# A change to a kernel

A Trainium2 kernel in raw Bass. Each change is traced through the code before it is run; then its result is given, and at the end why.

## The inputs

From the reference program:

~~~python
D_MODEL = 1024
BATCH = 1
SEQ = 1024
DEPTH = 1
DEC_BATCH = 1
DEC_SEQ = 64
PAST_LEN = 2048
CHUNK = 64
Q_BLOCK = 128
MIX_WIDTH = D_MODEL
DIFF_WIDTH = MIX_WIDTH // 2
SB_WIDTH = MIX_WIDTH - DIFF_WIDTH
DIFF_HEADS = 4
DIFF_QK_DIM = 64
DIFF_V_DIM = DIFF_WIDTH // DIFF_HEADS
DIFF_QK_WIDTH = DIFF_HEADS * 2 * DIFF_QK_DIM
SB_HEADS = 8
SB_HEAD_DIM = SB_WIDTH // SB_HEADS
IN_WIDTH = 2 * DIFF_QK_WIDTH + DIFF_WIDTH + 3 * SB_WIDTH
D_FF = -(-8 * D_MODEL // (3 * 256)) * 256
RMS_EPS = 1e-6
NEG_INF = -1e30
kernel_name = 'hymba_diff_stickbreak_stream_step'
_drawn_inputs = setup_inputs
def setup_inputs(seed: int = 0) -> dict:
    key = jax.random.key(seed)
    ks = jax.random.split(key, 20)
    f32 = jnp.float32
    nrm = lambda k, shape, scale: jax.random.normal(k, shape, f32) * scale
    return {
        'x_prompt': nrm(ks[0], (BATCH, SEQ, D_MODEL), 1.0),
        'x_sample': nrm(ks[1], (DEC_BATCH, DEC_SEQ, D_MODEL), 1.0),
        'cache_diff_k': nrm(ks[2], (DEPTH, DEC_BATCH, PAST_LEN, DIFF_HEADS, 2 * DIFF_QK_DIM), 1.0),
        'cache_diff_v': nrm(ks[3], (DEPTH, DEC_BATCH, PAST_LEN, DIFF_HEADS, DIFF_V_DIM), 1.0),
        'cache_sb_k': nrm(ks[4], (DEPTH, DEC_BATCH, PAST_LEN, SB_HEADS, SB_HEAD_DIM), 1.0),
        'cache_sb_v': nrm(ks[5], (DEPTH, DEC_BATCH, PAST_LEN, SB_HEADS, SB_HEAD_DIM), 1.0),
        'norm_attn_g': 1.0 + nrm(ks[6], (DEPTH, D_MODEL), 0.02),
        'w_in': nrm(ks[7], (DEPTH, D_MODEL, IN_WIDTH), D_MODEL ** -0.5),
        'lambda_q1': nrm(ks[8], (DEPTH, DIFF_QK_DIM), 0.1),
        'lambda_k1': nrm(ks[9], (DEPTH, DIFF_QK_DIM), 0.1),
        'lambda_q2': nrm(ks[10], (DEPTH, DIFF_QK_DIM), 0.1),
        'lambda_k2': nrm(ks[11], (DEPTH, DIFF_QK_DIM), 0.1),
        'diff_subln_g': 1.0 + nrm(ks[12], (DEPTH, DIFF_V_DIM), 0.02),
        'w_out': nrm(ks[13], (DEPTH, MIX_WIDTH, D_MODEL), MIX_WIDTH ** -0.5),
        'norm_ffn_g': 1.0 + nrm(ks[14], (DEPTH, D_MODEL), 0.02),
        'w_gate': nrm(ks[15], (DEPTH, D_MODEL, D_FF), D_MODEL ** -0.5),
        'w_up': nrm(ks[16], (DEPTH, D_MODEL, D_FF), D_MODEL ** -0.5),
        'w_down': nrm(ks[17], (DEPTH, D_FF, D_MODEL), D_FF ** -0.5),
        'norm_final_g': 1.0 + nrm(ks[18], (D_MODEL,), 0.02),
    }
def setup_inputs(seed=0):
    import zlib
    import numpy as np
    out = dict(_drawn_inputs(seed))
    spreads = {}
    factors = {'norm_attn_g': 2.734,
     'lambda_k1': 8.0,
     'lambda_q2': 8.0,
     'diff_subln_g': 6.046,
     'norm_ffn_g': 4.566,
     'norm_final_g': 8.402,
     'cache_diff_k': 8.0,
     'cache_diff_v': 8.0}
    for name, (base, spread) in spreads.items():
        noise = np.random.default_rng([zlib.crc32(name.encode()), seed]).standard_normal(out[name].shape)
        drawn = base * np.exp(spread * noise) if base else spread * noise
        out[name] = __import__('jax').numpy.asarray(drawn.astype(out[name].dtype))
    for name, factor in factors.items():
        out[name] = (out[name] * factor).astype(out[name].dtype)
    return out
~~~

## The kernel

This version passes the check below. Parts that the changes do not touch are left out, as marked.

~~~python
import itertools
import math
from contextlib import ExitStack
import concourse.bass as bass
from concourse import mybir
F32 = mybir.dt.float32
F32R = mybir.dt.float32r
ALU = mybir.AluOpType
ACT = mybir.ActivationFunctionType
AX = mybir.AxisListType
P = 128
CHUNK = 64
# ... lines 13 to 15 left out
BANK = 512
# ... lines 17 to 25 left out
def rstd_pool(nc, pool, ms, sumsq, rstd, neg_half, width, done, count):
    nc.gpsimd.tensor_scalar(ms, sumsq, 1.0 / width, EPS, ALU.mult, ALU.add).then_inc(done, 1)
    pool.wait_ge(done, 2 * count + 1)
    nc.gpsimd.tensor_tensor(rstd, ms, neg_half, ALU.pow).then_inc(done, 1)
def project(nc, t):
    tiles = token_tiles(t["seq"], t["dec"])
    dec = t["dec"]
    NT, T = len(tiles), t["seq"] + dec
    D = t["x_prompt"].shape[1]
    KD = D // P
    NG = t["w_in"].shape[1] // BANK
    w_in = t["w_in"].rearrange("(k p) n -> p k n", p=P)
    with ExitStack() as ctx:
        def sbuf(name, shape, dtype=F32):
            return ctx.enter_context(nc.sbuf_tensor(name, shape, dtype))
        def psum(name, shape):
            return ctx.enter_context(nc.psum_tensor(name, shape, F32))
        def sem(name):
            return ctx.enter_context(nc.semaphore(name))
        x_sb = sbuf("x_sb", [P, 3, D])
        xn = sbuf("xn", [P, 2, D])
        squares = sbuf("squares", [P, D])
        g_sb = sbuf("g_sb", [P, D])
# ... lines 49 to 51 left out
        nT_hi = sbuf("nT_hi", [P, KD, T + dec], F32R)
        nT_lo = sbuf("nT_lo", [P, KD, T], F32R)
        w_raw = sbuf("w_raw", [P, 2, KD, BANK])
        w_hi, w_lo = ([t["shared"][:, (2 * b + a) * KD * BANK:(2 * b + a + 1) * KD * BANK]
                       .rearrange("p (k n) -> p k n", k=KD) for b in range(2)] for a in range(2))
        out_sb = t["staging"][:, 0:4 * BANK].rearrange("p (s n) -> p s n", n=BANK)
# ... lines 58 to 77 left out
        early = g_sb[:, 0:6 * CHUNK].rearrange("p (j n) -> p j n", n=CHUNK)
# ... lines 79 to 83 left out
        def _(sp):
# ... lines 85 to 89 left out
            for i in range(NT):
# ... lines 91 to 95 left out
                if i == 0:
                    sp.dma_start(g_sb[:], t["norm_attn_g"].partition_broadcast(P)).then_inc(g_loaded, 16)
# ... lines 98 to 109 left out
            for slot, kind in zip(t["raw_order"], "qk"):
                sp.dma_start(t["staging"][:, slot * BANK:(slot + 1) * BANK].rearrange("p (i n) -> p i n", n=P),
# ... lines 112 to 114 left out
        def _(pool):
            def split_w(g):
                for k in range(0, KD, 1 if g else 2):
# ... lines 118 to 120 left out
                    nc.gpsimd.tensor_tensor(w_lo[g % 2][:, k], w_raw[:, g % 2, k],
                                            w_hi[g % 2][:, k].bitcast(F32), ALU.subtract).then_inc(w_lo_done, 1)
# ... lines 123 to 132 left out
        def _(act):
            def square(i):
                n = tiles[i][1]
                act.wait_ge(x_loaded[i % 3], 16 * (i // 3 + 1))
                norm_rows_act(nc, act, x_sb[0:n, i % 3], squares[0:n], sumsq[0:n, i:i + 1], squared, i)
# ... lines 138 to 145 left out
            def evacuate(m):
# ... lines 147 to 150 left out
                nc.scalar.copy(out_sb[0:n, m % 4], ps_proj[0:n, m % 4]).then_inc(evacuated, 1)
# ... lines 152 to 154 left out
            for i in range(NT):
# ... lines 156 to 158 left out
                for j in range(2):
                    q = 2 * i + j
                    act.wait_ge(turned, q + 1)
                    nc.scalar.copy(nT_hi[:, 4 * j:4 * j + 4, t0:t0 + n], ps_turn[:, q % 4, :, 0:n]).then_inc(n_hi, 1)
# ... lines 163 to 170 left out
        def _(dve):
            def split_w(g):
# ... lines 173 to 175 left out
                for k in range(KD):
                    nc.vector.tensor_copy(w_hi[g % 2][:, k], w_raw[:, g % 2, k]).then_inc(w_hi_done, 1)
            def norm(i):
# ... lines 179 to 184 left out
                nc.vector.scalar_tensor_tensor(xn[0:n, i % 2], x_sb[0:n, i % 3], rstd[0:n, i:i + 1], g_sb[0:n],
                                               ALU.mult, ALU.mult).then_inc(normed, 1)
            def split_n(i):
                t0, n = tiles[i]
                for j in range(2):
                    q = 2 * i + j
                    dve.wait_ge(n_hi, q + 1)
                    dst = nT_hi[:, 4 * j:4 * j + 4, T:T + n] if i == NT - 1 else nT_lo[:, 4 * j:4 * j + 4, t0:t0 + n]
                    nc.vector.tensor_tensor(dst, ps_turn[:, q % 4, :, 0:n],
                                            nT_hi[:, 4 * j:4 * j + 4, t0:t0 + n].bitcast(F32),
                                            ALU.subtract).then_inc(n_lo, 1)
            def sum_sample(g):
                m = g * NT + NT - 1
                dve.wait_ge(evacuated, m + 1)
                nc.vector.tensor_tensor(out_sb[0:dec, m % 4], ps_proj[dec:2 * dec, m % 4], out_sb[0:dec, m % 4],
                                        ALU.add).then_inc(summed, 1)
            norm(0)
            for half in range(2):
                dve.wait_ge(w_first_loaded[half], 16)
                for k in range(half * KD // 2, (half + 1) * KD // 2):
                    nc.vector.tensor_copy(w_hi[0][:, k], w_raw[:, 0, k]).then_inc(w_hi_done, 1)
                    if k % 2:
                        dve.wait_ge(w_hi_done, k + 1)
                        nc.vector.tensor_tensor(w_lo[0][:, k], w_raw[:, 0, k], w_hi[0][:, k].bitcast(F32),
                                                ALU.subtract).then_inc(w_lo_first, 1)
# ... lines 210 to 221 left out
            for j in range(2):
                nc.vector.tensor_tensor_reduce(lam_prod[:, j], lambdas[:, 2 * j], lambdas[:, 2 * j + 1],
                                               1.0, 0.0, ALU.mult, ALU.add, t["lam"][:, j:j + 1]).then_inc(t["lam_dve"], 1)
        @block.tensor
        def _(pe):
# ... lines 227 to 238 left out
            def multiply_sample(g):
                m = g * NT + NT - 1
                wide, narrow = ps_proj[:, m % 4], ps_proj[0:dec, m % 4]
                for k in range(KD):
                    both = nT_hi[:, k, T - dec:T + dec]
                    b_hi, b_lo = w_hi[g % 2][:, k], w_lo[g % 2][:, k]
# ... lines 245 to 252 left out
            for g in range(NG):
                for i in range(NT):
# ... lines 255 to 267 left out
                    for k in range(KD):
# ... lines 269 to 273 left out
                        b_hi, b_lo = w_hi[g % 2][:, k], w_lo[g % 2][:, k]
# ... lines 275 to 282 left out
    t0, n = token_tiles(t["seq"], t["dec"])[i]
# ... lines 284 to 290 left out
def attend(nc, t):
    seq, dec, past = t["seq"], t["dec"], t["past"]
    NU, ND, SPU = 8, 4, 5
    NSTEP, SB0 = NU * SPU, ND * SPU
# ... lines 295 to 303 left out
    RAW, RING, ZS, AT, LAG, POS = 6, 4, 4, 4, 2, 5
# ... lines 305 to 325 left out
    def blocks(x):
# ... lines 327 to 331 left out
    def groups(x):
        sizes = (4, 4, 3, 3, 3) if is_sample(x) else (3, 3, 3) if is_diff(x) else (4, 4, 4, 4, 2)
        ends = list(itertools.accumulate(sizes))
        return [blocks(x)[b - a:b] for a, b in zip(sizes, ends)]
# ... lines 336 to 350 left out
    for u in range(NU):
# ... lines 352 to 359 left out
    KD = t["w_out"].shape[0] // P
# ... lines 361 to 400 left out
    with ExitStack() as ctx:
        def sbuf(name, shape, dtype=F32):
            return ctx.enter_context(nc.sbuf_tensor(name, shape, dtype))
        def psum(name, shape):
            return ctx.enter_context(nc.psum_tensor(name, shape, F32))
        def sem(name):
            return ctx.enter_context(nc.semaphore(name))
# ... lines 408 to 420 left out
        raw = t["staging"][:].rearrange("p (s i n) -> p s i n", s=RAW, n=P)
# ... lines 422 to 472 left out
        def _(sp):
# ... lines 474 to 562 left out
            for i in iterations:
# ... lines 564 to 566 left out
                if i % SPU == 1 and 0 <= (i + 4) // SPU < NU:
# ... lines 568 to 570 left out
                if i == NSTEP - 1:
                    sp.wait_ge(wo_lo_done, 2 * KD)
                    sp.wait_ge(prep_turned, PREPS * NU)
                    sp.wait_ge(shifted, VPIECES * (NU - ND))
# ... lines 575 to 580 left out
        def _(pool):
# ... lines 582 to 603 left out
            def split_w_out(n):
# ... lines 605 to 607 left out
                nc.gpsimd.tensor_tensor(t["wo_lo"][part], raw[:, slot_of(raw_of["wout", n])].rearrange("p a b -> p (a b)"),
                                        t["wo_hi"][part].bitcast(F32), ALU.subtract).then_inc(wo_lo_done, 1)
# ... lines 610 to 613 left out
        def _(act):
            nc.scalar.preload_act_table_set("natural_log_exp_and_others")
            def prepare(piece):
# ... lines 617 to 622 left out
                if what == "k":
                    nc.scalar.copy(kT_hi[u % 2][:, place:place + PP], src).then_inc(prep_hi, 1)
# ... lines 625 to 627 left out
                else:
# ... lines 629 to 631 left out
                    nc.scalar.copy(kT_hi[u % 2][:, place:place + dec], src[:, P:P + dec]).then_inc(prep_hi, 1)
# ... lines 633 to 656 left out
            def collect(x, g):
# ... lines 658 to 662 left out
                last = nc.scalar.copy(aT[:, G % AT, 0:f], ps_aT[:, G % 2, 0:f])
                if f < len(bl):
                    m = bl[f][4]
                    last = nc.scalar.copy(aT[0:m, G % AT, f], ps_aT[0:m, G % 2, f])
# ... lines 667 to 709 left out
        def _(dve):
            def prepare(piece):
# ... lines 712 to 715 left out
                if what == "k":
                    nc.vector.tensor_tensor(kT_lo[u % 2][:, place:place + PP], src,
                                            kT_hi[u % 2][:, place:place + PP].bitcast(F32),
                                            ALU.subtract).then_inc(prep_lo, 1)
                elif what == "q":
                    nc.vector.scalar_tensor_tensor(qT_lo[u % 2][:, place:place + PP], src, QSCALE,
                                                   qT_hi[u % 2][:, place:place + PP].bitcast(F32), ALU.mult,
                                                   ALU.subtract).then_inc(prep_lo, 1)
                else:
                    for a in HALVES:
                        part = (slice(a, a + CHUNK), slice(a, a + CHUNK))
                        nc.vector.scalar_tensor_tensor(qS_lo[u % 2][part], src[a:a + CHUNK, 0:dec], QSCALE,
                                                       qS_hi[u % 2][part].bitcast(F32), ALU.mult, ALU.subtract)
                    nc.vector.tensor_tensor(kT_lo[u % 2][:, place:place + dec], src[:, P:P + dec],
                                            kT_hi[u % 2][:, place:place + dec].bitcast(F32),
                                            ALU.subtract).then_inc(prep_lo, 1)
# ... lines 732 to 749 left out
            def read_scores(x, j):
# ... lines 751 to 763 left out
                for h in range(banks(x)):
# ... lines 765 to 775 left out
                    nc.vector.tensor_tensor_reduce(z(x, h * HALF + off + a, m), ps_z[:, (e + h) % RING, 0:m], table,
                                                   1.0, start, ALU.add, ALU.min,
# ... lines 778 to 780 left out
            def combine(x, r):
# ... lines 782 to 799 left out
                nc.vector.scalar_tensor_tensor(z(x, off, n), z(x, HALF + off, n), ratio[:, x % 4, r:r + 1],
                                               z(x, off, n), ALU.mult, ALU.add).then_inc(ready, 1)
# ... lines 802 to 815 left out
            def shift(piece):
# ... lines 817 to 822 left out
                if rows >= P:
                    cur = v[u % 2][:, place:place + rows // P]
                    nc.vector.tensor_tensor(cur, raw[:, slot_of(e)], cur, ALU.subtract).then_inc(shifted, 1)
                else:
                    cur = v[u % 2][0:rows, place]
                    nc.vector.tensor_tensor(cur, raw[0:rows, slot_of(e), 0], cur, ALU.subtract).then_inc(shifted, 1)
            def split_w_out(n):
                k, j = divmod(n, 2)
                e = raw_of["wout", n]
                if n == 0:
                    dve.wait_ge(scored, seg0[SPU * (NU - 1)])
# ... lines 834 to 836 left out
            def negative_lambda():
                dve.wait_ge(lam_act, 1)
                nc.vector.tensor_tensor(lam[:, 4:5], lam[:, 3:4], lam[:, 2:3], ALU.subtract).then_inc(lam_dve, 1)
                dve.wait_ge(lam_dve, 3)
                nc.vector.tensor_scalar(lam[:, 5:6], lam[:, 4:5], -LAM_INIT, None, ALU.add).then_inc(lam_dve, 1)
# ... lines 842 to 884 left out
        def _(pe):
# ... lines 886 to 898 left out
            def prepare(piece):
# ... lines 900 to 902 left out
                bank = bank_of["prep", piece]
                pe.wait_ge(raw_loaded[slot_of(e)], raw_landed[e])
                release(bank)
                ps = ps_z[:, bank % RING]
# ... lines 907 to 958 left out
            def values(G):
# ... lines 960 to 974 left out
                for i, (r, k, h, _, m) in enumerate(groups(x)[g]):
                    w = aT[0:m, G % AT, i]
                    n = parts(x)[r][2]
                    first, final = k == 0, (k + 1) * P >= n
                    val = v[u % 2][0:m, (NB if is_sample(x) else 0) + k]
                    out = ps_o[:, x % 2]
                    if is_diff(x):
                        last = nc.tensor.matmul(out[:, r * P:(r + 1) * P], w, val, start=first, stop=final)
                    elif is_sample(x):
                        for a in HALVES:
                            last = nc.tensor.matmul(out[a:a + CHUNK, 0:dec], val[:, a:a + CHUNK], w[:, a:a + CHUNK],
                                                    start=first, stop=final)
                    else:
                        a = h * CHUNK
                        last = nc.tensor.matmul(out[a:a + CHUNK, r * P:(r + 1) * P], val[:, a:a + CHUNK], w,
                                                start=first, stop=final)
# ... lines 991 to 1010 left out
def mix(nc, t):
    tiles = token_tiles(t["seq"], t["dec"])
    NT = len(tiles)
    D = t["x_prompt"].shape[1]
    KD = D // P
    DW = t["mixed1"].shape[1]
    NH = DW // P
    HK = KD // 2
    wo_hi, wo_lo = t["wo_hi"], t["wo_lo"]
    lam = t["lam"]
    with ExitStack() as ctx:
        def sbuf(name, shape, dtype=F32):
            return ctx.enter_context(nc.sbuf_tensor(name, shape, dtype))
        def psum(name, shape):
            return ctx.enter_context(nc.psum_tensor(name, shape, F32))
        def sem(name):
            return ctx.enter_context(nc.semaphore(name))
# ... lines 1028 to 1036 left out
        g_sb = sbuf("g3", [P, D])
# ... lines 1038 to 1063 left out
        n_out = sem("n_out")
        h_stored = t["h_stored"]
        n_hi, n_lo, sums = t["n_hi"], t["n_lo"], t["sums"]
        raw_n, part_hi, part_lo = t["raw_n"], t["part_hi"], t["part_lo"]
        TH, near = t["half"], t["seq"] - t["half"]
        block = ctx.enter_context(nc.Block())
        @block.sync
        def _(sp):
            def load_h(j):
                m = tiles[j][1]
                if j >= 3:
                    sp.wait_ge(h_stored[j % 3], 16 * (j // 3))
                    sp.wait_ge(normed, j - 2)
                sp.dma_start(h_ring[0:m, j % 3], split_rows(tiles, t["x_prompt"], t["x_sample"], j)) \
                    .then_inc(h_loaded[j], 16)
            sp.dma_start(subln[:], t["diff_subln_g"].partition_broadcast(P)).then_inc(subln_loaded, 16)
            sp.dma_start(g_sb[:], t["norm_ffn_g"].partition_broadcast(P)).then_inc(g_loaded, 16)
            for s in range(4):
                sp.wait_ge(t["o_stored"][s], 32 * len(range(s, 40, 4)))
            for i in range(3):
                load_h(i)
            for i in range(2, NT):
# ... lines 1086 to 1093 stand in the diff
        @block.gpsimd
        def _(pool):
            def head_norm(i):
                n = tiles[i][1]
                pool.wait_ge(combined, 5 * i + 2)
                rstd_pool(nc, pool, head_ms[0:n, i], head_sq[0:n, i], head_rstd[0:n, i],
                          t["neg_half"][0:n, 0:NH], P, head_rstd_done, i)
            def row_norm(i):
                n = tiles[i][1]
                pool.wait_ge(squared, i + 1)
                rstd_pool(nc, pool, ms[0:n, i:i + 1], sumsq[0:n, i:i + 1], rstd[0:n, i:i + 1],
                          t["neg_half"][0:n, 0:1], D, rstd_done, i)
            head_norm(0)
            head_norm(1)
            for i in range(NT + 1):
                if i >= 1:
                    row_norm(i - 1)
                if i + 2 < NT:
                    head_norm(i + 2)
                if i in (6, 7):
                    k = i - 6
                    pool.wait_ge(n_hi, k + 1)
                    nc.gpsimd.tensor_tensor(part_lo[k], raw_n[k][0], part_hi[k].bitcast(F32),
                                            ALU.subtract).then_inc(n_lo, 1)
        @block.scalar
        def _(act):
            def split_m(i):
# ... lines 1121 to 1124 left out
                nc.scalar.copy(mT_hi[:, i % 2, HK:, 0:n], ms_raw[:, i % 2, :, 0:n]).then_inc(m_hi, 1)
                act.wait_ge(turned, i + 1)
                nc.scalar.copy(mT_hi[:, i % 2, 0:HK, 0:n], ps_m[:, i % 2, :, 0:n]).then_inc(m_hi, 1)
            split_m(0)
            for i in range(NT + 1):
                if i + 1 < NT:
                    split_m(i + 1)
                if i >= 1:
# ... lines 1133 to 1139 left out
                    for j in range(2):
                        act.wait_ge(n_turned, 2 * (i - 1) + j + 1)
                        for h, col, a, m in halves_of(t0, n, TH):
                            last = nc.scalar.copy(raw_n[j][h][:, :, col:col + m], ps_n[:, j, :, a:a + m])
                        last.then_inc(n_out, 1)
                    if i == 6:
                        act.wait_ge(n_out, 10)
                        for k in range(2):
                            nc.scalar.copy(part_hi[k], raw_n[k][0]).then_inc(n_hi, 1)
        @block.vector
        def _(dve):
            def combine(i):
# ... lines 1152 to 1154 left out
                squares = squares_m[0:n]
                dve.wait_ge(m_loaded[i % 2], m_landed(i))
                if i == NT - 1:
                    nc.vector.tensor_tensor(d, m1[0:n], d, ALU.add).then_inc(lam_combined, 1)
# ... lines 1159 to 1161 left out
                nc.vector.tensor_tensor(squares, d, d, ALU.mult).then_inc(combined, 1)
                dve.wait_ge(combined, 5 * i + 1)
                nc.vector.tensor_reduce(head_sq[0:n, i], squares.rearrange("p (h v) -> p h v", h=NH),
                                        AX.X, ALU.add).then_inc(combined, 1)
# ... lines 1166 to 1176 left out
            def split_m(i):
# ... lines 1178 to 1180 left out
                nc.vector.tensor_tensor(lo[:, HK:], ms_raw[:, i % 2, :, 0:n],
                                        mT_hi[:, i % 2, HK:, 0:n].bitcast(F32), ALU.subtract).then_inc(m_lo, 1)
                dve.wait_ge(m_hi, 2 * i + 2)
                nc.vector.tensor_tensor(lo[:, 0:HK], ps_m[:, i % 2, :, 0:n],
                                        mT_hi[:, i % 2, 0:HK, 0:n].bitcast(F32), ALU.subtract).then_inc(m_lo, 1)
            def add(i):
                n = tiles[i][1]
                for j in range(2):
# ... lines 1189 to 1191 left out
                    if i == NT - 1:
                        nc.vector.tensor_tensor(hh, ps_h[n:2 * n, m % 4], hh, ALU.add).then_inc(lows_added, 1)
                        dve.wait_ge(lows_added, j + 1)
                    nc.vector.tensor_tensor(hh, ps_h[0:n, m % 4], hh, ALU.add).then_inc(h_added, 1)
            def norm(i):
                n = tiles[i][1]
                dve.wait_ge(rstd_done, 2 * (i + 1))
                nc.vector.scalar_tensor_tensor(xn[0:n], h_ring[0:n, i % 3], rstd[0:n, i:i + 1], g_sb[0:n],
                                               ALU.mult, ALU.mult).then_inc(normed, 1)
            def first_sums():
# ... lines 1202 to 1204 left out
                nc.vector.tensor_tensor(b11, b12, b11, ALU.subtract).then_inc(sums, 1)
            def second_sums():
                dve.wait_ge(sums, 1)
                nc.vector.tensor_tensor(t["spare"][:, :, 0:near], raw_n[1][1][:, :, 0:near], raw_n[0][0][:, :, 0:near],
                                        ALU.subtract).then_inc(sums, 1)
# ... lines 1210 to 1212 left out
            for i in range(NT + 1):
                if i == NT:
                    first_sums()
                if i >= 1:
                    dve.wait_ge(h_loaded[i - 1], 16)
                    add(i - 1)
# ... lines 1219 to 1229 left out
        def _(pe):
            def turn_m(i):
# ... lines 1232 to 1235 left out
                for k in range(HK):
# ... lines 1237 to 1285 left out
def feed(nc, t):
    seq, dec = t["seq"], t["dec"]
    tiles = token_tiles(seq, dec)
    NT, T = len(tiles), seq + dec
    D = t["x_prompt"].shape[1]
    KD = D // P
    HK = KD // 2
    TH = t["half"]
    near = seq - TH
    CW = TH // 2
    WIDTH = HK * TH
    NF = t["w_gate"].shape[1] // P
    NU = NF
    NPROD = 7
    M = NPROD * NU
    RING = 6
    G = NF // 2
    NY = 2 * NT
    AREAS = 7
    with ExitStack() as ctx:
        def sbuf(name, shape, dtype=F32):
            return ctx.enter_context(nc.sbuf_tensor(name, shape, dtype))
        def psum(name, shape):
            return ctx.enter_context(nc.psum_tensor(name, shape, F32))
        def sem(name):
            return ctx.enter_context(nc.semaphore(name))
        staging, shared, blocks, raw_n, spare = t["staging"], t["shared"], t["blocks"], t["raw_n"], t["spare"]
        part_late = sbuf("part_late", [P, 2 * WIDTH], F32R)
        areas = t["areas"] + [part_late[:]]
        part_hi, part_lo = ([x[:, s * WIDTH:(s + 1) * WIDTH].rearrange("p (k n) -> p k n", k=HK) for x in areas]
                            for s in range(2))
        IN_SHARED = (shared.shape[1] - 6 * WIDTH) // (2 * HK * P)
        ring_more = sbuf("ring_more", [P, (RING - IN_SHARED) * 2 * HK * P], F32R)
        def ring_slot(s):
            x, s = (shared[:, 6 * WIDTH:], s) if s < IN_SHARED else (ring_more, s - IN_SHARED)
            return [x[:, (2 * s + a) * HK * P:(2 * s + a + 1) * HK * P].rearrange("p (k n) -> p k n", k=HK)
                    for a in range(2)]
        ring = [ring_slot(s) for s in range(RING)]
        first = sbuf("first", [P, TH])
        s4 = sbuf("s4", [P, HK, P])[:]
        s1, s2 = (staging[:, 2 * D + a * HK * P:2 * D + (a + 1) * HK * P].rearrange("p (k n) -> p k n", k=HK)
                  for a in range(2))
        pair_raw = t["pair_raw"]
        gate = blocks[:, 3 * WIDTH:3 * WIDTH + 4 * TH].rearrange("p (b n) -> p b n", n=TH)
        hidden = blocks[:, 4 * WIDTH:4 * WIDTH + 4 * TH].rearrange("p (b n) -> p b n", n=TH)
        ps = psum("ps_up", [P, 4, 2, BANK])
        ps_y = ps[:].rearrange("p a b n -> p (a b) n")
        def bank(u, s):
            return ps[:, (NPROD * u + s) % 4, :, 0:CW]
# ... lines 1335 to 1343 stand in the diff
            return x[:, hi:hi + T + dec], x[:, lo:lo + T - dec], x[:, w_hi:w_hi + D], x[:, w_lo:w_lo + D]
        sumsq = sbuf("sumsq4", [P, NT])
        ms = sbuf("ms4", [P, NT])
        rstd = sbuf("rstd4", [P, NT])
        n_hi, n_lo, sums = t["n_hi"], t["n_lo"], t["sums"]
        pair_loaded = t["pair_loaded"]
        w_sums = sem("w_sums")
        w_hi_done = sem("w_hi_done4")
        w_lo_done = sem("w_lo_done4")
        multiplied = sem("multiplied4")
        first_done = sem("first_done")
        gate_done = sem("gate_done")
        c11_done = sem("c11_done")
        p165_done = sem("p165_done")
        p16_done = sem("p16_done")
        p167_done = sem("p167_done")
        c22_done = sem("c22_done")
        c21_done = sem("c21_done")
        c12_done = sem("c12_done")
        hidden_done = sem("hidden_done")
        hidden_stored = sem("hidden_stored")
        hT_loaded = sem("hT_loaded")
        wd_loaded = sem("wd_loaded")
        f_hi = sem("f_hi")
        h_lo = sem("h_lo")
        h_lo_s = sem("h_lo_s")
        wd_lo_done = sem("wd_lo_done")
        h_loaded = [sem(f"h_back{i}") for i in range(NT)]
        g_loaded = sem("g_loaded4")
        y_done = sem("y_done")
        y_added = sem("y_added")
        lows_added = sem("lows_added4")
        squared = sem("squared4")
        rstd_done = sem("rstd_done4")
        y_normed = sem("y_normed")
        y_stored = sem("y_stored")
        block = ctx.enter_context(nc.Block())
        def raw_parts(u):
            x = pair_raw[u % 2]
            return x[:, 0:HK, 0:P], x[:, HK:, 0:P], x[:, 0:HK, P:], x[:, HK:, P:]
        def product_source(m):
            u, s = divmod(m, NPROD)
            a11, a12, a21, a22 = raw_parts(u)
            return ((a11, 0), (a12, 0), (s2, 2), (s1, 1), (a21, 3), (a22, 0), (s4, 4))[s]
        def done(u, s):
            return NPROD * u + s + 1
        @block.sync
        def _(sp):
            def load(u):
                if u == 1:
                    sp.wait_ge(n_lo, 3)
                    sp.wait_ge(sums, 6)
                elif u >= 2:
                    sp.wait_ge(w_lo_done, NPROD * (u - 2) + 6)
                    sp.wait_ge(w_sums, 4 * (u - 1))
                load_pair(t, sp, u, pair_raw[u % 2])
            def store_hidden(p):
                sp.wait_ge(hidden_done, p + 1)
                dst = t["hT_dram"].rearrange("(f p) n -> p f n", p=P)[:, 2 * p:2 * p + 2]
                sp.dma_start(dst, hidden.rearrange("p (f b) n -> p f (b n)", f=2)).then_inc(hidden_stored, 16)
# ... lines 1404 to 1414 stand in the diff
            def load_h(i):
                t0, n = tiles[i]
                if i == 0:
                    sp.wait_ge(n_lo, AREAS)
                if i == 4:
                    sp.wait_ge(w_lo_done, M)
                if i == 6:
                    sp.wait_ge(hidden_done, NU // 2)
                if i == 8:
                    sp.wait_ge(hidden_stored, 16 * (NU // 2))
                sp.wait_ge(t["h_stored"][i % 3], 16 * (i // 3 + 1))
                sp.dma_start(h_all[0:n, i], t["h_dram"][t0:t0 + n, :]).then_inc(h_loaded[i], 16)
            load(1)
            for p in range(NU // 2):
                for u in (2 * p + 2, 2 * p + 3):
                    if u < NU:
                        load(u)
                if p == NU // 2 - 1:
                    for i in range(4):
                        load_h(i)
                    load_f(0)
# ... lines 1436 to 1448 stand in the diff
                sp.dma_start(split_rows(tiles, t["y_prompt"], t["y_sample"], i), h_all[0:n, i]) \
                    .then_inc(y_stored, 16)
            sp.wait_ge(y_stored, 16 * NT)
        @block.gpsimd
        def _(pool):
            for m in range(M):
                pool.wait_ge(w_hi_done, m + 1)
                w_hi, w_lo = ring[m % RING]
                nc.gpsimd.tensor_tensor(w_lo, product_source(m)[0], w_hi.bitcast(F32),
                                        ALU.subtract).then_inc(w_lo_done, 1)
# ... lines 1459 to 1467 stand in the diff
            for i in range(NT):
                n = tiles[i][1]
                pool.wait_ge(squared, i + 1)
                rstd_pool(nc, pool, ms[0:n, i:i + 1], sumsq[0:n, i:i + 1], rstd[0:n, i:i + 1],
                          t["neg_half"][0:n, 0:1], D, rstd_done, i)
        @block.scalar
        def _(act):
            def split_w(m):
                u, s = divmod(m, NPROD)
                src, needs = product_source(m)
                act.wait_ge(pair_loaded[u % 2], 16 * (u // 2 + 1))
                if needs:
                    act.wait_ge(w_sums, 4 * u + needs)
                if m == IN_SHARED:
                    for i in range(3):
                        act.wait_ge(t["h_stored"][i], 16 * len(range(i, NT, 3)))
                if m >= RING:
                    act.wait_ge(multiplied, m - RING + 1)
                nc.scalar.copy(ring[m % RING][0], src).then_inc(w_hi_done, 1)
            def split_n(k):
                src = (spare, raw_n[0][0], raw_n[0][1], raw_n[1][0], raw_n[1][1])[k - 2]
                if k < 6:
                    act.wait_ge(sums, (4, 3, 5, 6)[k - 2])
                nc.scalar.copy(part_hi[k], src).then_inc(n_hi, 1)
            def keep_first(u):
                if u >= 1:
                    act.wait_ge(p16_done, u)
                act.wait_ge(multiplied, done(u, 0))
                nc.scalar.copy(two(first[:]), bank(u, 0)).then_inc(first_done, 1)
            def gate_values(u):
                act.wait_ge(c12_done, u + 1)
                nc.scalar.activation(gate, gate, ACT.Silu).then_inc(gate_done, 1)
            def split_f(f):
                hT_hi, _, w_hi, _ = area(f)
                if f < AREAS:
                    act.wait_ge(multiplied, done(NU - 1, f))
# ... lines 1504 to 1510 stand in the diff
            split_w(1)
            split_n(2)
            split_w(2)
            split_n(3)
            split_w(3)
            for n in range(M):
                u, s = divmod(n, NPROD)
                if s == 0:
                    keep_first(u)
                if u == 0 and s in (0, 1, 2):
                    split_n(4 + s)
                if n + RING - 2 < M:
                    split_w(n + RING - 2)
                if s == 1 and u % 2 == 1:
                    gate_values(u - 1)
            for f in range(NF):
                split_f(f)
            act.wait_ge(wd_lo_done, NF)
            for i in range(NT):
                n = tiles[i][1]
                act.wait_ge(y_added, NY * (G - 1) + 2 * (i + 1))
                norm_rows_act(nc, act, h_all[0:n, i], squares[0:n], sumsq[0:n, i:i + 1], squared, i)
        @block.vector
        def _(dve):
            def sum_n(k):
                rest = slice(near, TH)
                b11, b12, b21, b22 = raw_n[0][0], raw_n[0][1], raw_n[1][0], raw_n[1][1]
                if k == 0:
                    nc.vector.tensor_tensor(b11[:, :, rest], b12[:, :, rest], b11[:, :, rest],
                                            ALU.subtract).then_inc(sums, 1)
                elif k == 1:
                    dve.wait_ge(sums, 3)
                    nc.vector.tensor_tensor(spare[:, :, rest], b22[:, :, rest], b11[:, :, rest],
                                            ALU.subtract).then_inc(sums, 1)
                elif k == 2:
                    dve.wait_ge(sums, 3)
                    nc.vector.tensor_tensor(b12, b22, b12, ALU.subtract).then_inc(sums, 1)
                else:
                    dve.wait_ge(n_lo, 2)
                    dve.wait_ge(sums, 4)
                    nc.vector.tensor_tensor(b21, b21, spare, ALU.subtract).then_inc(sums, 1)
            def split_n(k):
                src = (spare, raw_n[0][0], raw_n[0][1], raw_n[1][0], raw_n[1][1])[k - 2]
                dve.wait_ge(n_hi, k + 1)
                nc.vector.tensor_tensor(part_lo[k], src, part_hi[k].bitcast(F32), ALU.subtract).then_inc(n_lo, 1)
            def sum_w(u, k):
                a11, a12, a21, a22 = raw_parts(u)
                if k == 0:
                    dve.wait_ge(pair_loaded[u % 2], 16 * (u // 2 + 1))
                if u and k != 2:
                    dve.wait_ge(w_lo_done, NPROD * (u - 1) + (4, 3, None, 7)[k])
                if k in (1, 3):
                    dve.wait_ge(w_sums, 4 * u + (1 if k == 1 else 2))
                if k == 2:
                    dve.wait_ge(w_sums, 4 * u + 1)
                dst, x, y, op = ((s1, a21, a22, ALU.add), (s2, s1, a11, ALU.subtract),
                                 (a21, a11, a21, ALU.subtract), (s4, a12, s2, ALU.subtract))[k]
                nc.vector.tensor_tensor(dst, x, y, op).then_inc(w_sums, 1)
            def out(u):
                return hidden if u % 2 else gate
            def sum_12(u):
                dve.wait_ge(multiplied, done(u, 1))
                dve.wait_ge(first_done, u + 1)
                if u == 0:
                    dve.wait_ge(n_lo, 4)
                if u == 1:
                    dve.wait_ge(n_lo, 5)
                if u % 2 == 0 and u >= 2:
                    dve.wait_ge(hidden_done, u // 2)
                if u % 2 == 1 and u >= 3:
                    dve.wait_ge(hidden_stored, 16 * (u // 2))
                nc.vector.tensor_tensor(two(out(u)[:, 0]), bank(u, 1), two(first[:]), ALU.add).then_inc(c11_done, 1)
            def sum_16(u):
                dve.wait_ge(multiplied, done(u, 2))
                nc.vector.tensor_tensor(two(out(u)[:, 1]), bank(u, 2), two(first[:]), ALU.add).then_inc(p16_done, 1)
            def sum_167(u):
                dve.wait_ge(multiplied, done(u, 4))
                dve.wait_ge(p16_done, u + 1)
                nc.vector.tensor_tensor(two(out(u)[:, 2]), bank(u, 4), two(out(u)[:, 1]),
                                        ALU.add).then_inc(p167_done, 1)
            def sum_165(u):
                c12 = two(out(u)[:, 1])
                nc.vector.tensor_tensor(c12, bank(u, 3), c12, ALU.add).then_inc(p165_done, 1)
            def sum_1675(u):
                dve.wait_ge(p167_done, u + 1)
                nc.vector.tensor_tensor(two(out(u)[:, 3]), bank(u, 3), two(out(u)[:, 2]),
                                        ALU.add).then_inc(c22_done, 1)
            def sum_1674(u):
                dve.wait_ge(multiplied, done(u, 5))
                c21 = two(out(u)[:, 2])
                nc.vector.tensor_tensor(c21, bank(u, 5), c21, ALU.add).then_inc(c21_done, 1)
            def sum_1653(u):
                dve.wait_ge(multiplied, done(u, 6))
                dve.wait_ge(p165_done, u + 1)
                c12 = two(out(u)[:, 1])
                nc.vector.tensor_tensor(c12, bank(u, 6), c12, ALU.add).then_inc(c12_done, 1)
            def hidden_values(u):
                dve.wait_ge(gate_done, u // 2 + 1)
                dve.wait_ge(c12_done, u + 1)
                nc.vector.tensor_tensor(hidden, hidden, gate, ALU.mult).then_inc(hidden_done, 1)
            def add_tile(g, i):
# ... lines 1612 to 1614 left out
                for j in range(2):
# ... lines 1616 to 1618 left out
                    if i == NT - 1:
                        nc.vector.tensor_tensor(hh, ps_y[n:2 * n, (4 + y) % 8], hh, ALU.add).then_inc(lows_added, 1)
                        dve.wait_ge(lows_added, 2 * g + j + 1)
                    nc.vector.tensor_tensor(hh, ps_y[0:n, (4 + y) % 8], hh, ALU.add).then_inc(y_added, 1)
            def final_norm(i):
                n = tiles[i][1]
                dve.wait_ge(rstd_done, 2 * (i + 1))
                nc.vector.scalar_tensor_tensor(h_all[0:n, i], h_all[0:n, i], rstd[0:n, i:i + 1], g_sb[0:n],
# ... lines 1627 to 1636 left out
            for u in range(NU):
# ... lines 1638 to 1643 left out
                elif u + 1 < NU:
# ... lines 1645 to 1653 left out
                if u + 1 < NU:
                    sum_w(u + 1, 2)
                sum_1674(u)
                if u + 1 < NU:
# ... lines 1658 to 1671 left out
        def _(pe):
            def product(u, s):
                m = NPROD * u + s
                if m >= 4:
                    old, r = divmod(m - 4, NPROD)
                    read = (first_done, c11_done, p16_done, c22_done, p167_done, c21_done, c12_done)[r]
# ... lines 1678 to 1681 left out
                w_hi, w_lo = ring[m % RING]
                for c in range(2):
                    cols = slice(c * CW, (c + 1) * CW)
                    res = bank(u, s)[:, c]
                    for k in range(HK):
                        x_hi, x_lo = part_hi[s][:, k, cols], part_lo[s][:, k, cols]
                        nc.tensor.matmul(res, w_hi[:, k], x_hi, start=(k == 0), stop=False)
                        nc.tensor.matmul(res, w_hi[:, k], x_lo, start=False, stop=False)
                        last = nc.tensor.matmul(res, w_lo[:, k], x_hi, start=False, stop=(k == HK - 1))
                last.then_inc(multiplied, 1)
            def free_bank(y):
                if y < 2:
                    pe.wait_ge(c22_done, NU)
                elif y < 4:
                    pe.wait_ge(p167_done, NU)
                elif y < 6:
                    pe.wait_ge(c21_done, NU)
                elif y < 8:
                    pe.wait_ge(c12_done, NU)
                else:
                    pe.wait_ge(y_added, y - 7)
            def down(g):
                fs = (2 * g, 2 * g + 1)
                for f in fs:
                    pe.wait_ge(h_lo, f + 1)
                    pe.wait_ge(h_lo_s, f + 1)
                    pe.wait_ge(wd_lo_done, f + 1)
                for i in range(NT):
                    t0, n = tiles[i]
                    for j in range(2):
# ... lines 1712 to 1715 left out
                        for f in fs:
                            hT_hi, hT_lo, w_hi, w_lo = area(f)
                            b_h, b_l = w_hi[:, cols], w_lo[:, cols]
                            start, stop = f == fs[0], f == fs[1]
                            if i == NT - 1:
                                both = hT_hi[:, t0:t0 + 2 * n]
# ... lines 1722 to 1728 left out
                            nc.tensor.matmul(res, hT_hi[:, t0:t0 + n], b_h, start=start, stop=False)
                            nc.tensor.matmul(res, hT_hi[:, t0:t0 + n], b_l, start=False, stop=False)
                            last = nc.tensor.matmul(res, hT_lo[:, t0:t0 + n], b_h, start=False, stop=stop)
                        last.then_inc(y_done, 1)
            for u in range(NU):
# ... lines 1734 to 1737 left out
def encoder_step(nc, t):
    D = t["x_prompt"].shape[1]
    tiles = token_tiles(t["seq"], t["dec"])
    T = t["seq"] + t["dec"]
    with (
        nc.sbuf_tensor("ident", [P, P], F32) as ident,
        nc.sbuf_tensor("neg_half", [P, 4], F32) as neg_half,
        nc.sbuf_tensor("lam", [P, 8], F32) as lam,
        nc.semaphore("lam_dve") as lam_dve,
        nc.sbuf_tensor("staging", [P, 3 * D], F32) as staging,
        nc.sbuf_tensor("shared", [P, 2 * D * D // P], F32R) as shared,
# ... lines 1749 to 1756 left out
    ):
# ... lines 1758 to 1761 left out
        t.update(ident=ident, neg_half=neg_half, lam=lam, staging=staging, shared=shared)
        half = D // 2
        t["md"] = staging[:, 0:D].rearrange("p (s n) -> p s n", s=2)
        t["ms_raw"] = staging[:, D:2 * D].rearrange("p (s k n) -> p s k n", s=2, n=P)
        t["m1"] = staging[0:t["dec"], 2 * D:2 * D + half]
        t["squares_m"] = staging[:, 2 * D + half:3 * D]
        t["mixedT"] = nc.dram_tensor("mixedT", (half, T), F32, kind="Internal").ap()
# ... lines 1769 to 1772 left out
        t["h_dram"] = nc.dram_tensor("h_dram", (T, D), F32, kind="Internal").ap()
        t["hT_dram"] = nc.dram_tensor("hT_dram", (t["w_gate"].shape[1], T), F32, kind="Internal").ap()
# ... lines 1775 to 1792 left out
        TH, HK = T // 2, D // P // 2
        WIDTH = HK * TH
        with (
            nc.sbuf_tensor("blocks", [P, 5 * WIDTH], F32) as blocks,
            nc.sbuf_tensor("parts_early", [P, 6 * WIDTH], F32R) as parts_early,
        ):
            def block_of(i):
                return blocks[:, i * WIDTH:(i + 1) * WIDTH].rearrange("p (k n) -> p k n", k=HK)
            t["raw_n"] = [[block_of(3), block_of(4)], [block_of(0), block_of(1)]]
            t["spare"], t["blocks"], t["half"] = block_of(2), blocks, TH
# ... lines 1803 to 1805 left out
            t["part_hi"], t["part_lo"] = ([x[:, s * WIDTH:(s + 1) * WIDTH].rearrange("p (k n) -> p k n", k=HK)
                                           for x in areas] for s in range(2))
            t["pair_raw"] = [staging[:, 0:2 * D].rearrange("p (k n) -> p k n", k=D // P),
                             blocks[:, 2 * WIDTH:2 * WIDTH + 2 * D].rearrange("p (k n) -> p k n", k=D // P)]
            mix(nc, t)
            feed(nc, t)
_INS = ['x_prompt', 'x_sample', 'cache_diff_k', 'cache_diff_v', 'cache_sb_k', 'cache_sb_v', 'norm_attn_g', 'w_in',
        'lambda_q1', 'lambda_k1', 'lambda_q2', 'lambda_k2', 'diff_subln_g', 'w_out', 'norm_ffn_g', 'w_gate', 'w_up',
        'w_down', 'norm_final_g']
_OUTS = ['y_prompt', 'y_sample', 'prompt_diff_k', 'prompt_diff_v', 'prompt_sb_k', 'prompt_sb_v',
         'sample_diff_k', 'sample_diff_v', 'sample_sb_k', 'sample_sb_v']
def kernel(**inputs):
# ... lines 1818 to 1822 left out
    seq, dec, past, D = xp.shape[1], xs.shape[1], ck.shape[2], xp.shape[2]
    half = D // 2
    two_d = {"x_prompt": (seq, D), "x_sample": (dec, D), "w_in": inputs["w_in"].shape[1:],
             "w_out": inputs["w_out"].shape[1:], "w_gate": inputs["w_gate"].shape[1:],
             "w_up": inputs["w_up"].shape[1:], "w_down": inputs["w_down"].shape[1:]}
# ... lines 1828 to 1865 left out
~~~

## The check

Each version is built for the chip and then run in the instruction-level simulator with its race detector on. The run must end, and the outputs must be finite and agree with the reference within bounds. A version can fail by a data race, a semaphore race, a deadlock, NaN or inf, wrong values, a read of memory that it has not written, or a refusal by the build. The simulator fills memory that was never written with NaN and refuses most reads of bytes that still belong to an earlier tile. The race detector takes semaphore waits and drains, with what follows from them, as order. Queue order serves between TensorE's matmuls and transposes, except in the row-tile case below; on another engine it does not order a compute instruction's write after an earlier compute instruction's read, whatever the distance. It also counts as data races, when nothing orders them, two engines on one PSUM bank and 32-partition quadrant, reads included; two matmuls from different row tiles of one tiling mode into one bank and quadrant; and two Pool instructions in which different Q7 cores both read or both write the same 16 partitions, the cores being counted from each operand's start partition. A wait on an engine's compute instruction covers its earlier compute instructions. Most reads of SBUF or PSUM bytes last written under another tensor's name are refused, padding included.

## Change 1, to the kernel above

~~~diff
--- before.py
+++ after.py
@@ -1086,8 +1086,8 @@
                 sp.wait_ge(turned, i - 1)
                 sp.wait_ge(m_lo, 2 * (i - 1))
                 load_mixed(t, sp, i)
-                if i + 1 < NT:
-                    load_h(i + 1)
+                if i >= 3:
+                    load_h(i)
             sp.wait_ge(turned, NT)
             sp.wait_ge(m_lo, 2 * NT)
             load_pair(t, sp, 0, t["pair_raw"][0])
@@ -1335,9 +1335,10 @@
         def two(x):
             return x.rearrange("p (c n) -> p c n", c=2)
         h_all = blocks[:, 0:NT * D].rearrange("p (i n) -> p i n", n=D)
-        g_sb = blocks[:, NT * D:(NT + 1) * D]
-        wd_raw, hT_raw = staging[:, 0:D], staging[:, D:D + T]
-        squares = staging[:, 0:D]
+        wd_raw = staging[:, 0:D]
+        squares, g_sb = staging[:, 0:D], staging[:, D:2 * D]
+        def hT_raw(f):
+            return blocks[:, NT * D:NT * D + T] if f and f % 2 == 0 else staging[:, D:D + T]
         def area(f):
             x = areas[f % AREAS]
             hi, lo, w_hi, w_lo = itertools.accumulate((0, T + dec, T - dec, D))
@@ -1404,11 +1405,16 @@
             def load_f(f):
                 if f == 0:
                     sp.wait_ge(w_lo_done, M)
-                else:
+                if f == 1:
                     sp.wait_ge(h_lo, f)
                     sp.wait_ge(h_lo_s, f)
+                if f == 2:
+                    sp.wait_ge(hidden_stored, 16 * (NU // 2))
+                if f >= 3:
+                    sp.wait_ge(h_lo, f - 1)
+                    sp.wait_ge(h_lo_s, f - 1)
                 sp.wait_ge(hidden_stored, 16 * (f // 2 + 1))
-                sp.dma_start(hT_raw, t["hT_dram"][f * P:(f + 1) * P, :]).then_inc(hT_loaded, 16)
+                sp.dma_start(hT_raw(f), t["hT_dram"][f * P:(f + 1) * P, :]).then_inc(hT_loaded, 16)
                 if f:
                     sp.wait_ge(wd_lo_done, f)
                 sp.dma_start(wd_raw, t["w_down"][f * P:(f + 1) * P, :]).then_inc(wd_loaded, 16)
@@ -1436,13 +1442,13 @@
                     load_h(4)
                     load_h(5)
                     load_f(1)
-                    load_f(2)
                 store_hidden(p)
             for i in range(6, NT):
                 load_h(i)
+            for f in range(2, NF):
+                load_f(f)
+            sp.wait_ge(h_lo, NF)
             sp.dma_start(g_sb, t["norm_final_g"].partition_broadcast(P)).then_inc(g_loaded, 16)
-            for f in range(3, NF):
-                load_f(f)
             for i in range(NT):
                 n = tiles[i][1]
                 sp.wait_ge(y_normed, i + 1)
@@ -1459,9 +1465,9 @@
             for f in range(NF):
                 hT_hi, hT_lo, w_hi, w_lo = area(f)
                 pool.wait_ge(f_hi, 2 * f + 1)
-                nc.gpsimd.tensor_tensor(hT_hi[:, T:], hT_raw[:, seq:], hT_hi[:, seq:T].bitcast(F32),
+                nc.gpsimd.tensor_tensor(hT_hi[:, T:], hT_raw(f)[:, seq:], hT_hi[:, seq:T].bitcast(F32),
                                         ALU.subtract).then_inc(h_lo_s, 1)
-                nc.gpsimd.tensor_tensor(hT_lo, hT_raw[:, 0:seq], hT_hi[:, 0:seq].bitcast(F32),
+                nc.gpsimd.tensor_tensor(hT_lo, hT_raw(f)[:, 0:seq], hT_hi[:, 0:seq].bitcast(F32),
                                         ALU.subtract).then_inc(h_lo, 1)
                 pool.wait_ge(f_hi, 2 * f + 2)
                 nc.gpsimd.tensor_tensor(w_lo, wd_raw, w_hi.bitcast(F32), ALU.subtract).then_inc(wd_lo_done, 1)
@@ -1504,7 +1510,7 @@
                 else:
                     act.wait_ge(y_done, NY * ((f - AREAS) // 2 + 1))
                 act.wait_ge(hT_loaded, 16 * (f + 1))
-                nc.scalar.copy(hT_hi[:, 0:T], hT_raw).then_inc(f_hi, 1)
+                nc.scalar.copy(hT_hi[:, 0:T], hT_raw(f)).then_inc(f_hi, 1)
                 act.wait_ge(wd_loaded, 16 * (f + 1))
                 nc.scalar.copy(w_hi, wd_raw).then_inc(f_hi, 1)
             split_w(0)
~~~

### Trace

1. The hunks in order.
 a. `mix`, sync: `load_h(i + 1)` under `i + 1 < NT` becomes `load_h(i)` under `i >= 3`. Touches `h_ring`, `h_loaded[j]`, `h_stored`, `normed`.
 b. `feed`, views: `g_sb` moves from `blocks` to `staging[:, D:2 * D]`; `hT_raw` becomes a function, in `blocks` for even f from 2, otherwise in `staging`.
 c. `load_f`: the waits on `h_lo` and `h_lo_s` become f for f = 1, none for f = 2, f - 1 from f = 3; f = 2 gains a `hidden_stored` wait; the DMA goes to `hT_raw(f)` and still increments `hT_loaded`.
 d. Sync tail: `load_f(2)` leaves the pair loop, f = 2 to NF - 1 follow the `load_h` loop, and the `g_sb` load follows them behind `h_lo >= NF`.
 e. Pool and ACT read `hT_raw(f)`.

2. Sizes. D = 1024, seq = 1024, dec = 64, T = 1088. `token_tiles` is left out; `WIDTH` and the sample tile imply NT = 9. TH = 544, HK = 4, WIDTH = 2176, `blocks` is 10880 columns. D_FF = 11 * 256 = 2816, so NF = NU = 22, G = 11, NPROD = 7, M = 154.

3. Hunk a. The old loop loaded tiles 3 to 8 at i = 2 to 7. The new one loads tiles 3 to 8 at i = 3 to 8, so each tile is loaded once.
 At i = 3 the queue passes `turned >= 2` and `m_lo >= 4`, issues `load_mixed`, then `load_h(3)` waits `h_stored[0] >= 16` and `normed >= 1`. At i = 8 it waits `turned >= 7`, then `normed >= 6`.
 Could the later position close a cycle? `add(i)` waits on `h_loaded[i]`, which now needs tile i - 2 turned. Tile i - 2 must be turned before its own `add(i - 2)`, which stands two DVE iterations ahead of `add(i)`. Nothing printed that leads to turning tile i - 2 lies behind `add(i)`. The slot protection inside `load_h` is unchanged and each tile has its own semaphore, so hunk a holds on the printed lines.

4. Hunk b, bounds. `h_all` is columns 0 to 9216. `hT_raw(2)` is 9216 to 10304, inside 10880. The staging form is 1024 to 2112, as before; `g_sb` is 1024 to 2048; `wd_raw` and `squares` are 0 to 1024. There is no overlap between `wd_raw` and `hT_raw` or `g_sb`, and no new allocation.

5. Who held columns 9216 to 10304? `hidden` begins at 4 * WIDTH = 8704 and ends at 10880. Is its last reader finished when `load_f(2)` writes? The reader is `store_hidden(10)`, issued before it in the last pair iteration. Line `sp.wait_ge(hidden_stored, 16 * (NU // 2))` waits for all eleven stores, 176. The last DVE write precedes the store by `hidden_done`. `gate` ends at 8704 and `pair_raw[1]` at 6400. This overlay is ordered.

6. Reuse of the two `hT_raw` areas. For f = 3 the previous user of staging is f = 1; `h_lo >= 2` and `h_lo_s >= 2` mean Pool has finished f = 1, and Pool's `f_hi` wait puts ACT's copy of f = 1 earlier still. For f = 4, `h_lo >= 3` covers f = 2. For f = 21, `h_lo >= 20` means f = 19 is finished. Data reuse is covered for every f from 3; f = 2 uses fresh space and f = 1 waits for f = 0.

7. `g_sb` in staging: its last occupant is `hT_raw(21)`. `sp.wait_ge(h_lo, NF)` stands behind Pool's last read, and ACT's copy of f = 21 precedes that through `f_hi`. The write is ordered. Whether DVE waits for `g_loaded` late enough to avoid a cycle with the down products lies in left-out lines; nothing printed puts it before the products.

8. Now the counter, since two loads are meant to be in flight. ACT does `act.wait_ge(hT_loaded, 16 * (f + 1))`, and every load does `.then_inc(hT_loaded, 16)` on that one semaphore. Can load f + 1 be issued before load f has landed?
 In the old code load f waited `h_lo >= f`, so Pool had finished f - 1, which required ACT's wait on load f - 1: one load outstanding at most.

9. Trip f = 1 to f = 2. `load_f(1)` issues `hT_raw(1)`, then waits `wd_lo_done >= 1`, which concerns f = 0, then issues `wd_raw`. Next come `store_hidden(10)`, `load_h(6)` to `load_h(8)`, and `load_f(2)`. Its waits are `hidden_stored >= 176` and `hidden_stored >= 32`. None concerns the landing of `hT_raw(1)`. The `h_stored` waits belong to the mix stage. So `hT_raw(2)` can be issued with `hT_loaded` at 16 and load 1 still outstanding. ACT waits for 32 for f = 1, and increments of load 1 or load 2 can supply it.

10. Trip f = 2 to f = 3. `load_f(2)` issues its hT DMA, waits `wd_lo_done >= 2` (f = 1 finished), and issues `wd_raw`. `load_f(3)` waits `h_lo >= 2`, `h_lo_s >= 2`, `hidden_stored >= 32`; all say only that f = 1 is finished. It then issues `hT_raw(3)`. `hT_loaded` stands at 32 with two loads of 16 outstanding, and ACT's wait for f = 2 asks for 48.
 A middle trip, f = 11: `h_lo >= 10` and `wd_lo_done >= 10` from load 10 show f = 9 finished; load 10 may be in flight when load 11 starts. The last, f = 21, is the same with load 20.

11. Does the shared SP queue put these completions in order? The Trainium skill's DMA page says completion is not FIFO per issuing engine and that two in-flight DMAs sharing one semaphore let early completions of the later one fill the count, and it asks for one semaphore per in-flight slot. So the wait at 48 may pass on load 3's increments, or a mixture. ACT would then copy `hT_raw(2)` before its bytes are all there, also an unordered read.

12. Could `wd_loaded` rescue it? ACT waits for it only after the hT copy, and `load_f` guards it with `wd_lo_done >= f`, so it stays at one load outstanding but comes too late for the wait on `hT_loaded`. Pool waits on `f_hi`, which derives from the same ACT wait.

13. Hunk e otherwise: Pool and ACT read SBUF views of widths 64, 1024 and 1088 matching their partners; operands stay legal. Issue order in d: `load_f(2)` and on come after `store_hidden(10)`, so the `hidden_stored` waits can be met. ACT's `y_done` wait for f = 7 needs group 0 only, fed by f = 0 and 1. No deadlock appears in the printed lines.

14. Weighing. Buffers are protected, but `hT_loaded` is shared by two loads in flight: from f = 1 and 2 onward the waits at 32, 48 and up can be met by different increments. The missing order exists in the program regardless of actual arrival times, and it is the semaphore itself that is ambiguous; the stale read of `hT_raw` is its consequence. The forecast is a semaphore race on `hT_loaded`, with a data race on `hT_raw` as the next candidate.

Verdict before the run: it fails with a semaphore race (chance of passing: 7 in 100).

### Result

The version failed with a semaphore race.

~~~text
SemaphoreRace: Activation (I-10539) waits for semaphore $218 hT_loaded >= 48, which can be met by SP (I-9288) (incremented it to 48) and also by SP (I-9294) (incremented it to 64): on hardware the wait may pass after either.
~~~

## Trying a fix

Step 10 found it: ACT's `hT_loaded >= 48` is the wait for f = 2; SP's increments to 48 (I-9288) and 64 (I-9294) are loads 2 and 3. One counter per in-flight load repairs it; parity keeps the intended overlap, which stricter issue waits would remove.

~~~diff
--- before.py
+++ after.py
@@ -1364,5 +1364,5 @@
         hidden_done = sem("hidden_done")
         hidden_stored = sem("hidden_stored")
-        hT_loaded = sem("hT_loaded")
+        hT_loaded = [sem(f"hT_loaded{s}") for s in range(2)]
         wd_loaded = sem("wd_loaded")
         f_hi = sem("f_hi")
@@ -1415,5 +1415,5 @@
                     sp.wait_ge(h_lo_s, f - 1)
                 sp.wait_ge(hidden_stored, 16 * (f // 2 + 1))
-                sp.dma_start(hT_raw(f), t["hT_dram"][f * P:(f + 1) * P, :]).then_inc(hT_loaded, 16)
+                sp.dma_start(hT_raw(f), t["hT_dram"][f * P:(f + 1) * P, :]).then_inc(hT_loaded[f % 2], 16)
                 if f:
                     sp.wait_ge(wd_lo_done, f)
@@ -1510,5 +1510,5 @@
                 else:
                     act.wait_ge(y_done, NY * ((f - AREAS) // 2 + 1))
-                act.wait_ge(hT_loaded, 16 * (f + 1))
+                act.wait_ge(hT_loaded[f % 2], 16 * (f // 2 + 1))
                 nc.scalar.copy(hT_hi[:, 0:T], hT_raw(f)).then_inc(f_hi, 1)
                 act.wait_ge(wd_loaded, 16 * (f + 1))
~~~

Load f and load f + 2 share a counter. Load 2 follows `h_lo >= 1`, and later loads follow `h_lo >= f - 1`, so ACT has passed the wait for the earlier load. Both parities count 16 to 176 over eleven loads. The patch adds one semaphore; $218 with the 22 printed after it stays below 256. A fault in left-out lines, such as the place of the `g_loaded` wait, could still show, but passing is likely. Chance of passing: 89 in 100.

The patched version passed the check.

The run confirms that one counter per parity removes the race on `hT_loaded`; the patched version was not run on a chip. The patch cures the fault and gives up nothing of the change: no wait before a load was added, so loads f and f + 1 can still overlap. `wd_loaded` needs no such split, because `wd_lo_done >= f` keeps one load outstanding. The pass covers the hunks together, and none was run alone.

## Why change 1 failed

A count that two DMAs in flight can both raise does not show which of them landed, unless the wait counts them both. The message states this rule for the wait, and the Trainium skill's DMA page agrees: completion is not FIFO per issuing engine, and early completions of a later DMA can fill the count, with stale reads seen on trn2.

Before the change, `sp.wait_ge(h_lo, f)` for each f > 0 kept one load outstanding. A chip could copy an incomplete `hT_raw(2)`; not run there.

The trace in hindsight. The forecast was right. Step 10 decided it, and steps 8 and 11 supply what held before and why queue order does not help.

Step 2's NT = 9 is inferred from sizes, and steps 3, 7 and 13 lean on lines left out. The patched version keeps hunk a and the `g_sb` move as they were, so its pass shows no fault from them in this check.

No message names step 9's ambiguity at 32, so it stays unconfirmed. Step 9 passes over that `hidden_stored >= 176` counts `store_hidden(10)`, issued behind load 1: by the Trainium skill's DMA page, each engine's increment for that store lands only after that engine's earlier writes, which may put load 1's landing before load 2. Nothing of that kind stands between loads 2 and 3. Step 10 also says too much where it counts `hidden_stored >= 32` among the waits that show f = 1 finished: that wait shows only that stores of `hidden` landed, and the other two show it. The stale read of `hT_raw`, the next candidate of step 14, is the consequence of the same count; no message reports it, and the patched version closes it with the same counters.

To carry over. When a single DMA buffer becomes two and the reuse wait is relaxed by one trip, check that each load in flight has its own completion semaphore and its own count, or that each wait counts every load that may be in flight, since waits that protect the bytes do not show that the previous load landed.
